# A change to a kernel

A Trainium2 kernel in raw Bass. Each change is traced through the code before it is run; then its result is given, and at the end why.

## The inputs

From the reference program:

~~~python
D_MODEL = 1024
BATCH = 1
SEQ = 1024
DEPTH = 1
DEC_BATCH = 1
DEC_SEQ = 32
PAST_LEN = 512
CHUNK = 64
HEAD_DIM = 64
FOX_HEADS = 8
SWA_HEADS = 8
SWA_KV_HEADS = 2
SWA_GROUP = SWA_HEADS // SWA_KV_HEADS
WINDOW = 128
WIN_CHUNKS = WINDOW // CHUNK
NUM_BUCKETS = 32
MAX_DISTANCE = 128
D_FF = 2816
CONV_W = 3
Q_BLOCK = 128
RMS_EPS = 1e-6
FORGET_BIAS_INIT = 3.0
FOX_W = FOX_HEADS * HEAD_DIM
SWA_W = SWA_HEADS * HEAD_DIM
SWA_KV_W = SWA_KV_HEADS * HEAD_DIM
IN_W = 3 * FOX_W + FOX_HEADS + SWA_W + 2 * SWA_KV_W + 2 * D_MODEL
SCALE = HEAD_DIM ** -0.5
kernel_name = 'hybrid_fox_swa_convffn_stream'
_drawn_inputs = setup_inputs
def setup_inputs(seed: int = 0) -> dict:
    key = jax.random.key(seed)
    ks = jax.random.split(key, 24)
    def nrm(k, shape, scale):
        return jax.random.normal(k, shape, jnp.float32) * scale
    return {
        'x_prompt': nrm(ks[0], (BATCH, SEQ, D_MODEL), 1.0),
        'x_sample': nrm(ks[1], (DEC_BATCH, DEC_SEQ, D_MODEL), 1.0),
        'cache_fox_k': nrm(ks[2], (DEPTH, DEC_BATCH, PAST_LEN, FOX_HEADS, HEAD_DIM), 1.0),
        'cache_fox_v': nrm(ks[3], (DEPTH, DEC_BATCH, PAST_LEN, FOX_HEADS, HEAD_DIM), 1.0),
        'cache_fox_logf': jax.nn.log_sigmoid(FORGET_BIAS_INIT + nrm(ks[4], (DEPTH, DEC_BATCH, PAST_LEN, FOX_HEADS), 1.0)),
        'cache_swa_k': nrm(ks[5], (DEPTH, DEC_BATCH, WINDOW, SWA_KV_HEADS, HEAD_DIM), 1.0),
        'cache_swa_v': nrm(ks[6], (DEPTH, DEC_BATCH, WINDOW, SWA_KV_HEADS, HEAD_DIM), 1.0),
        'state_ffn_conv': nrm(ks[7], (DEPTH, DEC_BATCH, CONV_W - 1, D_FF), 1.0),
        'rel_bias': nrm(ks[8], (NUM_BUCKETS, SWA_HEADS), 0.5),
        'norm_mix_pre': 1.0 + nrm(ks[9], (DEPTH, D_MODEL), 0.05),
        'norm_mix_post': 1.0 + nrm(ks[10], (DEPTH, D_MODEL), 0.05),
        'norm_ffn_pre': 1.0 + nrm(ks[11], (DEPTH, D_MODEL), 0.05),
        'norm_ffn_post': 1.0 + nrm(ks[12], (DEPTH, D_MODEL), 0.05),
        'w_in': nrm(ks[13], (DEPTH, D_MODEL, IN_W), D_MODEL ** -0.5),
        'fox_f_bias': FORGET_BIAS_INIT + nrm(ks[14], (DEPTH, FOX_HEADS), 0.5),
        'swa_sinks': nrm(ks[15], (DEPTH, SWA_HEADS), 0.5),
        'w_proj_fox': nrm(ks[16], (DEPTH, FOX_W, D_MODEL), FOX_W ** -0.5),
        'w_proj_swa': nrm(ks[17], (DEPTH, SWA_W, D_MODEL), SWA_W ** -0.5),
        'w_o': nrm(ks[18], (DEPTH, D_MODEL, D_MODEL), D_MODEL ** -0.5),
        'w_up': nrm(ks[19], (DEPTH, D_MODEL, 2 * D_FF), D_MODEL ** -0.5),
        'conv_w': nrm(ks[20], (DEPTH, CONV_W, D_FF), CONV_W ** -0.5),
        'conv_b': nrm(ks[21], (DEPTH, D_FF), 0.02),
        'w_down': nrm(ks[22], (DEPTH, D_FF, D_MODEL), D_FF ** -0.5),
    }
def setup_inputs(seed=0):
    import zlib
    import numpy as np
    out = dict(_drawn_inputs(seed))
    spreads = {}
    factors = {'swa_sinks': 8.0, 'conv_b': 4.812}
    for name, (base, spread) in spreads.items():
        noise = np.random.default_rng([zlib.crc32(name.encode()), seed]).standard_normal(out[name].shape)
        drawn = base * np.exp(spread * noise) if base else spread * noise
        out[name] = jnp.asarray(drawn.astype(out[name].dtype))
    for name, factor in factors.items():
        out[name] = (out[name] * factor).astype(out[name].dtype)
    return out
~~~

## The kernel

This version passes the check below. Parts that the changes do not touch are left out, as marked.

~~~python
import numpy as np
import concourse.bass as bass
from concourse import mybir
F32 = mybir.dt.float32
F32R = mybir.dt.float32r
ALU = mybir.AluOpType
ACT = mybir.ActivationFunctionType
AX = mybir.AxisListType
P = 128
D = 1024
KT = D // P
SEQ, DEC, PAST, WIN = 1024, 32, 512, 128
TOK = SEQ + DEC
NT = SEQ // P
HD = 64
# ... lines 16 to 33 left out
SLABS = [("f", 0)]
# ... lines 35 to 49 left out
SLAB = {name: n for n, name in enumerate(SLABS)}
S_F, S_WF = SLAB["f", 0], SLAB["wf", 0]
KEYS = [SLAB["fk", pair] for pair in range(PAIRS)] + [SLAB["sk", 0]]
VALUES = [SLAB["fv", pair] for pair in range(PAIRS)] + [SLAB["sv", 0]]
FILL = [SLAB["gate", gate] for gate in (0, 3, 5, 7)]
QUERIES = [SLAB["fq", pair] for pair in range(PAIRS)] + [SLAB["sq", 0]]
S_WS, S_FFN = SLAB["ws", 0], len(SLABS)
# ... lines 57 to 63 stand in the diff
HK = FT // 2
DOWN = ["P1", "P2", "P5", "P6", "P7", "P4", "P3"]
N_STEPS = HK * len(DOWN)
NOP, NRA, NRB, NIN = 4, 5, 6, 10
GROUP = 3
BANK_X, BANK_Y = (6, 7, 0, 1), (2, 4, 5, 3)
PRODUCT_BANKS = dict(P1=BANK_X, P2=BANK_X, P5=BANK_Y, P6=BANK_Y, P7=BANK_X, P4=BANK_X, P3=BANK_Y)
FRESH = ("P1", "P5", "P7")
RING_A, RING_B = ["P2", "P7", "P4", "P3"], ["P2", "P5", "P6", "P7", "P4", "P3"]
SUMS_A, SUMS_B = ["P5", "P6", "P7", "P3"], ["P5", "P6", "P7", "P4"]
SAMPLE = dict(P1=(BANK_Y[3], 0), P2=(BANK_Y[3], HK), P5=(BANK_X[3], 0), P3=(BANK_X[0], HK))
FINAL = [4, 5, 6, 7, NT, 0, 1, 2, 3]
LOADS = [(p, x, k) for p, x, k in [("P1", "AB"[i % 2], i // 2) for i in range(2 * HK)]]
LOADS += [("P2", "AB"[i % 2], i // 2) for i in range(2 * NRA)]
LOADS += [("P5", "A21", k) for k in range(HK)]
for k in range(NRA, HK):
    LOADS += [("P2", "A", k), ("P2", "B", k)]
    LOADS += [("P5", "A22", j) for j in (2 * (k - NRA), 2 * (k - NRA) + 1) if j < HK]
LOADS += [(p, "B", k) for p in ("P5", "P6") for k in range(HK)]
LOADS += [(p, "AB"[i % 2], i // 2) for p in ("P7", "P4", "P3") for i in range(2 * HK)]
# ... lines 84 to 86 left out
assert S_FFN % NSPL == 0
# ... lines 88 to 99 left out
def program(nc, x_prompt, x_sample, cache_fox_k, cache_fox_v, cache_fox_logf, cache_swa_k, cache_swa_v,
# ... lines 101 to 127 left out
    raw, _ = place("raw", [P, NRAW, KT, P])
    ring_h, _ = place("ring_h", [P, NSPL, KT, P], F32R)
    ring_l, _ = place("ring_l", [P, NSPL, KT, P], F32R)
# ... lines 131 to 241 left out
    HALF = 512
    BLOCK = 4 * HALF
    o_mh, o_ml, o_rh, o_rl = R3, R3 + 4 * KT * TOK, R1 - 24 * D, R1 - 12 * D
    o_raw = o_rh - 8 * D
    def block(name, offset, dt=F32):
        return place(name, [P, HALF], dt, offset=offset)[0]
# ... lines 248 to 254 stand in the diff
    a11_at = [o_raw_u, o_raw_v] + [strip(0, k, 0) for k in range(4)] + [o_tb[0] + BLOCK * i for i in range(4)]
    w1_at = [o_raw_u + BLOCK, o_raw_v + BLOCK] + [strip(1, k, 0) for k in range(4)]
    w1_at += [o_tb[0] + BLOCK * i for i in range(4, 8)]
    a11_at, w1_at = a11_at + [strip(0, 4, 0)], w1_at + [strip(1, 4, 0)]
    a21_at = [strip(lo, k, 1) for lo in range(2) for k in range(4)] + [strip(1, 7, 1)]
    a21_at += [ring_part(0, "P5"), ring_part(1, "P5")]
    a22_at = [o_tb[2] + BLOCK * i for i in range(8)] + [strip(1, k, 1) for k in (4, 5, 6)]
    ra_at = [strip(0, 6, 0), strip(1, 6, 0), strip(0, 7, 0), strip(1, 7, 0), ring_part(0, "P4")]
    o_ysm = o_tb[1]
    rb_at = [o_ysm + 8 * FT * DEC + BLOCK * i for i in range(5)] + [ring_part(1, "P4")]
    assert rb_at[4] + BLOCK <= o_tb[2] and len(ra_at) == NRA and len(rb_at) == NRB
    op_at = [[o_sw4 + BLOCK * i for i in range(4)],
             [ring_part(0, "P1"), ring_part(1, "P1"), ring_part(0, "P6"), ring_part(1, "P6")],
             [ring_part(0, "P2"), ring_part(1, "P2"), ring_part(0, "P7"), ring_part(1, "P7")],
             [o_t1f + BLOCK * i for i in range(4)]]
# ... lines 270 to 280 left out
    c11 = [block(f"c11_{t}", o_c + BLOCK * t) for t in range(4)]
    s5 = [block(f"s5_{t}", o_c + BLOCK * (4 + t)) for t in range(4)]
    assert o_c + 8 * BLOCK <= R2
    tlt, o2 = place("tlt", [FT, 4, P], offset=R2)
    z1 = block("z1", o2 + 2048)
    h0 = block("h0", o2 + 2048 + BLOCK)
    o2 = o2 + 2048 + 2 * BLOCK
    g5 = [block(f"g5_{t}", o2 + BLOCK * t) for t in range(4)]
    assert o2 + 4 * BLOCK <= o_t1f
# ... lines 290 to 299 left out
    sem = nc.alloc_semaphore
# ... lines 301 to 303 left out
    raw_in = [sem(f"raw_in{i}") for i in range(NRAW)]
    slab_split = sem("slab_split")
    x_in = [sem(f"x_in{i}") for i in range(NT + 1)]
    chunk_full = sem("chunk_full")
# ... lines 308 to 362 left out
    x1_out = [sem("x1_out0"), sem("x1_out1")]
    xt_in = [sem("xt_in0"), sem("xt_in1")]
    g_in = [sem("g_in0"), sem("g_in1")]
    conv_done = sem("conv_done")
    gelu_done = sem("gelu_done")
# ... lines 368 to 373 stand in the diff
    t_sum = [sem(f"t_sum{i}") for i in range(4)]
    t_hi = [sem(f"t_hi{i}") for i in range(4)]
    t_ready = [sem(f"t_ready{i}") for i in range(4)]
    y_done = sem("y_done")
# ... lines 378 to 425 left out
    def plain_done(f, i):
        return len(PLAIN_ORDER) * f + i + 1
    def product_done(f, name, c):
        return len(PLAIN_ORDER) * PLAIN + 14 * (f - PLAIN) + 2 * PRODUCTS.index(name) + c + 1
    UP_ALL = product_done(FT - 1, "P3", 1)
    def plain_evicted(f, kind_, t, c):
        return len(PLAIN_ORDER) * f + PLAIN_ORDER.index((kind_, t, c)) + 1
    def act_evicted(f, what, c):
        return len(PLAIN_ORDER) * PLAIN + 4 * (f - PLAIN) + dict(p1=0, c11=2)[what] + c + 1
    def dve_evicted(f, what, c):
        return 10 * (f - PLAIN) + 2 * ["u2", "u3", "c22", "c21", "c12"].index(what) + c + 1
    def blocks_made(f, name):
        return 7 * (f - PLAIN) + PRODUCTS.index(name) + 1
# ... lines 439 to 443 left out
    def wait_room(eng, what):
        if what == "raw_u":
            eng.wait_ge(w_ready, blocks_made(FT - 1, "P2"))
        elif what == "raw_v":
            eng.wait_ge(w_ready, blocks_made(FT - 1, "P4"))
        elif what == "sw4":
            eng.wait_ge(w_ready, blocks_made(FT - 1, "P3"))
        else:
            eng.wait_ge(up_full, product_done(FT - 1, what, 1))
# ... lines 453 to 467 left out
        return dict(p1=0, z1=4, c11=5, h0=9, s5=10)[what] + t + 1
    def dve_out(what, t=0):
        return dict(z1=0, g=1, c22=5, c21=9, h1=13, c12=14)[what] + t + 1
# ... lines 471 to 476 left out
    def wait_out_rooms(eng):
        eng.wait_ge(up_full, UP_ALL)
        eng.wait_ge(up_dve, dve_evicted(FT - 1, "c12", 1))
        eng.wait_ge(y_done, FT)
# ... lines 481 to 500 left out
    CHUNKS = len(owner)
# ... lines 502 to 617 left out
    with nc.Block() as block:
        def flat(slot):
            return slot.rearrange("p k c -> p (k c)")
        @block.sync
        def _(sp):
            def load(n, count_expr, dst, src):
                sp.wait_ge(slab_split, count_expr)
                sp.dma_start(dst, src).then_inc(raw_in[n % NRAW], 16)
            def slab_load(n):
                wait(sp, slab_split, n - NRAW + 1)
# ... lines 628 to 630 left out
                sp.dma_start(dst, src).then_inc(raw_in[n % NRAW], 16)
# ... lines 632 to 655 left out
            def up_load(f, j):
                n = S_FFN + 2 * f + j
                if f == 0:
                    sp.wait_ge(slab_split, n - NRAW + 1)
                elif f - 1 < PLAIN:
                    sp.wait_ge(slab_split, n - NRAW + 1)
                else:
                    sp.wait_ge(w_ready, blocks_made(f - 1, ("P2", "P4")[j]))
                sp.dma_start(raw[:, n % NRAW], cols(wup, j * FF + f * P)).then_inc(raw_in[n % NRAW], 16)
            def y_store(f):
                sp.wait_ge(y_done, f + 1)
                sp.dma_start(d_y[f], conv[f % 2][:, :]).then_inc(y_out[f % 2], 16)
            def down_load(name, x, k):
# ... lines 669 to 672 left out
                f = {("P1", "A"): k, ("P2", "A"): HK + k, ("P5", "A21"): k, ("P5", "A22"): HK + k, ("P4", "A"): HK + k,
                     ("P3", "A"): HK + k}.get((name, x))
                if f is None:
                    r, e = {("P1", "B"): (k, 0), ("P2", "B"): (HK + k, 0), ("P5", "B"): (k, 1), ("P6", "B"): (HK + k, 1),
                            ("P7", "A"): (k, 1), ("P7", "B"): (HK + k, 1), ("P4", "B"): (HK + k, 0),
                            ("P3", "B"): (HK + k, 1)}[name, x]
                    src = wd[P * r:P * r + P, HALF * e:HALF * e + HALF]
                else:
                    sp.wait_ge(y_out[f % 2], 16 * (f // 2 + 1))
                    t = x in ("A21", "A22") or name == "P4"
                    src = d_y[f][:, HALF * t:HALF * t + HALF]
                if name == "P1":
                    wait_room(sp, "raw_u" if k == 0 else "raw_v" if k == 1 else "P1" if k < 6 else "P6" if k < 10 else "P2")
                    dst = (a11 if x == "A" else w1)[k]
                elif x == "A21":
                    wait_room(sp, "P5" if k < 8 else "P3")
                    dst = a21[k]
                elif x == "A22":
                    wait_room(sp, "P4" if k < 8 else "P3")
                    dst = a22[k]
                elif x == "A":
                    j = HK * RING_A.index(name) + k
                    dst = ra[j % NRA]
                    if j < NRA:
                        wait_room(sp, "P4" if j == 4 else "P2")
                    else:
                        p, kk = divmod(j - NRA, HK)
                        sp.wait_ge(b_ready if RING_A[p] == "P7" else a_ready, step(RING_A[p], kk) + 1)
                else:
                    j = HK * RING_B.index(name) + k
                    dst = rb[j % NRB]
                    if j < NRB:
                        wait_room(sp, "P4" if j == 5 else "P7")
                    else:
                        p, kk = divmod(j - NRB, HK)
                        if RING_B[p] in ("P5", "P6"):
# ... lines 709 to 712 left out
            def sample_load(i):
# ... lines 714 to 716 left out
                wait_room(sp, "P2")
                sp.dma_start(ysr[i][:, :, :], d_y[f:f + HK].rearrange("f p c -> p f c")[:, :, SEQ + GAP:]).then_inc(ysr_in, 16)
            up_load(0, 0)
            up_load(0, 1)
            up_load(1, 0)
            up_load(1, 1)
# ... lines 723 to 735 stand in the diff
                    sample_load(0)
                if load == ("P5", "A21", 0):
                    y_store(FT - 2)
                if load == ("P2", "A", NRA):
                    y_store(FT - 1)
# ... lines 741 to 744 left out
            sp.wait_ge(sum_a, sum_a_made("P7", HK - 1))
# ... lines 746 to 761 left out
            sp.wait_ge(kv_out, 64 * (PAIRS + 1))
        def weight_block(f, name):
            n = S_FFN + 2 * f
            ru, rv = flat(raw[:, n % NRAW]), flat(raw[:, (n + 1) % NRAW])
            x = dict(P1=ru[:, 0:512], P2=ru[:, 512:1024], P4=rv[:, 512:1024], P5=sw4[:, 0, :], P6=sw4[:, 1, :],
# ... lines 767 to 773 stand in the diff
        @block.gpsimd
        def _(pool):
            order = Order(pool, pool_seq)
            order.link(nc.gpsimd.memset(zero, 0.0))
            order.link(nc.gpsimd.memset(power, -0.5))
            def split(src, high, low):
                order.link(nc.gpsimd.tensor_tensor(high, src, zero.to_broadcast(list(src.shape)), ALU.add))
                nc.gpsimd.tensor_tensor(low, src, high.bitcast(F32), ALU.subtract).then_inc(slab_split, 1)
            def ring_split(n):
                split(flat(raw[:, n % NRAW]), flat(ring_h[:, n % NSPL]), flat(ring_l[:, n % NSPL]))
# ... lines 784 to 798 left out
            for n in range(S_FFN):
                pool.wait_ge(raw_in[n % NRAW], 16 * (n // NRAW + 1))
                name, k = SLABS[n]
                if name != "wo":
                    if n >= NSPL:
                        pool.wait_ge(chunk_full, slab_end(S_WS if SLABS[n] == ("ws", 3) else n - NSPL))
                    if n == S_F:
                        high, src = ring_h[:, n, :, 0:FLOW], raw[:, n, :, 0:FLOW]
                        order.link(nc.gpsimd.tensor_tensor(high, src, zero.rearrange("p (k c) -> p k c", c=1)
                                                           .to_broadcast([P, KT, FLOW]), ALU.add))
                        nc.gpsimd.tensor_tensor(ring_h[:, n, :, FLOW:FLOW + HEADS], src[:, :, 0:HEADS],
                                                high[:, :, 0:HEADS].bitcast(F32), ALU.subtract).then_inc(slab_split, 1)
                    else:
                        ring_split(n)
                    if n < 3:
                        pre_scales((range(3, 5), range(5, 7), range(7, 9))[n])
                else:
                    pool.wait_ge(wo_high, k + 1)
                    if k == KT - 1:
                        for e in range(2):
                            pool.wait_ge(m_sum, 3 * KT - 3 + e)
                            cols_e = slice(512 * e, 512 * e + 512)
                            nc.gpsimd.tensor_tensor(wo_last_l[e][:, :], flat(raw[:, n % NRAW])[:, cols_e],
                                                    wo_last_h[:, cols_e].bitcast(F32), ALU.subtract
                                                    ).then_inc(slab_split if e else wo_half, 1)
                        continue
                    nc.gpsimd.tensor_tensor(wo[k][:, 1, :], flat(raw[:, n % NRAW]), wo[k][:, 0, :].bitcast(F32),
                                            ALU.subtract).then_inc(slab_split, 1)
            for t in range(NT + 1):
                mix_scales(t)
                if t % 2 and t // 2 < 2:
                    n = S_FFN + t // 2
                    pool.wait_ge(raw_in[n % NRAW], 16 * (n // NRAW + 1))
                    pool.wait_ge(chunk_full, CHUNKS)
                    ring_split(n)
# ... lines 834 to 846 stand in the diff
                    pool.wait_ge(raw_in[(n + i) % NRAW], 16 * ((n + i) // NRAW + 1))
                ru, rv = flat(raw[:, n % NRAW]), flat(raw[:, (n + 1) % NRAW])
                order.link(nc.gpsimd.tensor_tensor(sw4[:, 0, :], rv[:, 0:512], rv[:, 512:1024], ALU.add))
                order.link(nc.gpsimd.tensor_tensor(sw4[:, 1, :], sw4[:, 0, :], ru[:, 0:512], ALU.subtract))
                nc.gpsimd.tensor_tensor(sw4[:, 2, :], ru[:, 0:512], rv[:, 0:512], ALU.subtract)
                nc.gpsimd.tensor_tensor(sw4[:, 3, :], ru[:, 512:1024], sw4[:, 1, :], ALU.subtract).then_inc(sums_made, 1)
            def weight_lows(f):
                for i, name in enumerate(PRODUCTS):
                    pool.wait_ge(w_high, 7 * (f - PLAIN) + i + 1)
                    h, l, x = weight_block(f, name)
                    nc.gpsimd.tensor_tensor(l, x, h.bitcast(F32), ALU.subtract).then_inc(w_ready, 1)
            for f in range(1, PLAIN):
# ... lines 859 to 862 left out
            for f in range(PLAIN, FT):
# ... lines 864 to 902 left out
        def _(pe):
# ... lines 904 to 911 left out
            def dense_chunk(n, c, k_tiles=KT, xh=ht_h, xl=ht_l, col=0, q=None):
                q = position(n, c) if q is None else q
                pe.wait_ge(slab_split, n + 1)
# ... lines 915 to 922 left out
                mm.then_inc(chunk_full, 1)
# ... lines 924 to 932 left out
            def dense_half(n, c, i):
                q = position(n, c)
                if i == 0:
                    pe.wait_ge(slab_split, n + 1)
# ... lines 937 to 941 left out
                if i:
                    mm.then_inc(chunk_full, 1)
            def forget_dense(c):
                q = position(S_F, c)
                pe.wait_ge(slab_split, S_F + 1)
# ... lines 947 to 953 left out
                mm.then_inc(chunk_full, 1)
# ... lines 955 to 1168 left out
            for i in range(3 * KT):
# ... lines 1170 to 1173 left out
                pe.wait_ge(slab_split, n + 1)
# ... lines 1175 to 1182 left out
                mm.then_inc(chunk_full, 1)
# ... lines 1184 to 1189 left out
            for t in range(NT + 1):
# ... lines 1191 to 1194 left out
                for e in range(2):
                    wait(pe, mix_free, 2 * t + e - 5)
                    cols_e = slice(512 * e, 512 * e + 512)
                    for k in range(KT):
# ... lines 1199 to 1201 left out
                        elif t == 0 and (e == 0 or last):
                            pe.wait_ge(slab_split, SLAB["wo", k] + 1)
# ... lines 1204 to 1210 left out
            def plain_products(f):
                for i, (kind_, t, c) in enumerate(PLAIN_ORDER):
# ... lines 1213 to 1226 left out
                    pe.wait_ge(slab_split, n + 1)
# ... lines 1228 to 1231 left out
                    mm.then_inc(up_full, 1)
            def half_product(f, name, c, b, xh, xl, fresh_bank):
# ... lines 1234 to 1238 left out
                mm.then_inc(up_full, 1)
# ... lines 1240 to 1348 left out
            for k in range(HK - GROUP, HK):
                wait_operands(step("P3", k))
# ... lines 1351 to 1354 left out
                    mm = step_tile("P3", k, t)
                mm.then_inc(tile_full, 1)
        @block.scalar
        def _(act):
            order = Order(act, act_seq)
            cp = ACT.Copy
            def copy(out, in_, scale=1.0):
                return nc.scalar.activation(out, in_, cp, scale=scale)
# ... lines 1363 to 1375 left out
            def forget_lows(c):
                q = position(S_F, c)
                act.wait_ge(chunk_full, q + 1)
                copy(ls1[:, CH * c:CH * c + CH], bank[q % 3][FLOW:FLOW + HEADS, 0:CH]).then_inc(forget_low, 1)
# ... lines 1380 to 1398 left out
            def fold_low(v, w):
                act.wait_ge(pv_full, v + 1)
                wait(act, pv_free, v)
                copy(otmp[0:HD, 0:w], bank[7][HD:P, 0:w]).then_inc(pv_low, 1)
            def gate_store(i, c):
                j = 3 * i + c
                q = first_chunk[SLAB["gate", i]] + c
                act.wait_ge(chunk_full, q + 1)
                wait(act, gate_out[j % 2], 16 * (j // 2))
                copy(gst[:, j % 2, :], bank[q % 3][:, 0:CH]).then_inc(freed_act, 1)
                act.wait_ge(freed_act, reads["act"][q + 1])
                act.dma_start(d_gate[i][:, CH * c:CH * c + CH], gst[:, j % 2, :]).then_inc(gate_out[j % 2], 16)
            def query_highs(n, c, q_out, h0, sample):
                t0, w, d = split_tokens(c)
                q = first_chunk[n] + c
                act.wait_ge(chunk_full, q + 1)
# ... lines 1415 to 1418 left out
                copy(q_out[HD:P, h0 + 1, t0:t0 + w], b[HD:P, 0:w], SCALE).then_inc(hi_done, 1)
# ... lines 1420 to 1446 left out
            def head_queries(p, h):
# ... lines 1448 to 1452 left out
                copy(qf[HD * h:HD * h + HD, h, :], q[HD * h:HD * h + HD, 0:SEQ], SCALE).then_inc(qhi, 1)
            def head_values(p, h):
                act.wait_ge(kv_rows, 2 * p + 2)
                wait(act, pv_full, (p - 1) * V_PAIR + V_PAIR // 2 * (h + 1))
                copy(vhl[:, :, h, 0:HD], rowsn[:, 0:NT, HD * h:HD * h + HD]).then_inc(vhi, 1)
            def out_high(i):
                act.wait_ge(pv_free, V_PAIR * (i + 1))
                copy(ot_h[:, i, 0:SEQ], ot32[:, i, 0:SEQ]).then_inc(ot_high, 1)
            def sw_out_high(i):
                act.wait_ge(pv_free, V_SW + (NT if i < 2 else len(SWU)))
                copy(ot_h[:, i, 0:SEQ], ot32[:, i, 0:SEQ]).then_inc(ot_high, 1)
# ... lines 1464 to 1596 left out
            for s in range(SW_STEPS):
                if s == NT - 1:
                    act.wait_ge(freed_dve, reads["dve"][slab_end(SLAB["sq", 3])])
                    copy(qs[:, PAIRS + 2, :], ktn[:, SEQ:TOK], SCALE)
                    copy(qs[:, PAIRS + 3, :], vqn[:, SEQ:TOK], SCALE).then_inc(hi_done, 1)
# ... lines 1602 to 1644 left out
            def merge_high(i):
                j, c = divmod(i, 3)
                act.wait_ge(m_sum, i + 1)
                copy(m_h[:, j, CH * c:CH * c + CH], merge_bank(i)[:, 0:CH]).then_inc(mh_done, 1)
            W_HIGHS = [1, 3, 5, 9, 12, 15, 18, 21]
            def out_weight_high(k):
                n = SLAB["wo", k]
                act.wait_ge(raw_in[n % NRAW], 16 * (n // NRAW + 1))
                high = wo_last_h[:, :] if k == KT - 1 else wo[k][:, 0, :]
                copy(high, flat(raw[:, n % NRAW])).then_inc(wo_high, 1)
            for s in range(2):
                act.wait_ge(gate_out[s], 16 * (23 - s))
            act.wait_ge(chunk_full, first_chunk[S_WS])
# ... lines 1658 to 1673 left out
            act.wait_ge(chunk_full, CHUNKS)
# ... lines 1675 to 1699 left out
            def gelu(f):
                act.wait_ge(conv_done, f + 1)
                nc.scalar.activation(conv[f % 2][:, :], conv[f % 2][:, :], ACT.Gelu_apprx_tanh).then_inc(gelu_done, 1)
            def u_free(f):
                wait(act, conv_done, f - 1)
            def plain_evict(f, i):
                kind_, t, c = PLAIN_ORDER[i]
                act.wait_ge(up_full, plain_done(f, i))
# ... lines 1708 to 1712 left out
                if kind_ == "v" and i == 2:
                    wait(act, y_done, f - 1)
                for o, x, w in pieces(t, c):
                    dst = uext[:, f % 2, GAP + o:GAP + o + w] if kind_ == "u" else uv[f % 2][:, o:o + w]
                    ins = copy(dst, bank[b][:, x:x + w])
                ins.then_inc(up_act, 1)
            def weight_high(f, name):
                if name == "P1":
                    n = S_FFN + 2 * f
                    act.wait_ge(raw_in[n % NRAW], 16 * (n // NRAW + 1))
                if name == "P6":
                    act.wait_ge(sums_made, f - PLAIN + 1)
                if name == "P4":
                    n = S_FFN + 2 * f + 1
                    act.wait_ge(raw_in[n % NRAW], 16 * (n // NRAW + 1))
# ... lines 1728 to 1739 stand in the diff
                    act.wait_ge(up_full, plain_done(PLAIN - 1, 7))
                    copy(m_h[:, 0:4, HB:TOK], t1f[:, :, :]).then_inc(t_hi[i], 1)
                else:
                    g = {2: 0, 3: 1, 0: 2}[i]
                    copy(tb[g][0][:, :, :], tb[g][2][:, :, :]).then_inc(t_hi[i], 1)
            def p1_out(f, c):
                act.wait_ge(up_full, product_done(f, "P1", c))
                if f > PLAIN:
                    act.wait_ge(up_dve, dve_evicted(f - 1, "c21", c))
                copy(p1s[:, CB * c:CB * c + CB], bank[c][:, 0:CB]).then_inc(up_act, 1)
            def c11_out(f, c):
                act.wait_ge(up_full, product_done(f, "P2", c))
                if c == 0:
                    u_free(f)
                copy(uext[:, f % 2, GAP + CB * c:GAP + CB * c + CB], bank[c][:, 0:CB]).then_inc(up_act, 1)
            def operand_highs(s):
# ... lines 1756 to 1761 left out
                else:
                    wait_room(act, ("sw4", "P6", "P7")[s])
# ... lines 1764 to 1767 left out
                copy(o[0][:, :], raw_a(name, k)[:, :]).then_inc(a_high, 1)
# ... lines 1769 to 1772 left out
                copy(o[2][:, :], raw_b(name, k)[:, :]).then_inc(b_high, 1)
            def sample_high(i):
                act.wait_ge(ysr_in, 16 * (i + 1))
                act.wait_ge(up_full, product_done(FT - 1, "P7", 1))
                copy(ysm[:, HK * i:HK * i + HK, 0:DEC], ysr[i][:, :, :]).then_inc(ysm_high, 1)
            def move_out(name, dst):
                for t in range(4):
                    wait_tile(act, name, t)
                    copy(dst[t][:, :], bank[PRODUCT_BANKS[name][t]][:, :]).then_inc(act_moved, 1)
            def move_sample(name, dst):
                wait_tile(act, name, 3)
                copy(dst[0:2 * DEC, :], bank[SAMPLE[name][0]][0:2 * DEC, :]).then_inc(act_moved, 1)
# ... lines 1785 to 1794 left out
                square(t, e, 10 + t)
                nc.scalar.activation(stat[0:r, 40 + t:41 + t], stat[0:r, 10 + t:11 + t], ACT.Identity,
                                     bias=stat[0:r, 50 + t:51 + t]).then_inc(fin_eps, 1)
            for s in range(2):
                act.wait_ge(x1_out[s], 16 * (5 - s))
# ... lines 1800 to 1831 stand in the diff
                c11_out(f, 0)
# ... lines 1833 to 1842 stand in the diff
            operand_highs(2)
            operand_highs(3)
            gelu(FT - 1)
            for s in range(4, N_STEPS):
                operand_highs(s)
# ... lines 1848 to 1850 left out
                if (name, k) == ("P2", 2):
                    wait_out_rooms(act)
                    move_out("P1", p1b)
                    move_sample("P1", z1)
                if (name, k) == ("P5", 2):
                    move_out("P2", c11)
                    move_sample("P2", h0)
                if (name, k) == ("P6", 2):
                    move_out("P5", s5)
                if name == "P4" and k == 3:
                    act.wait_ge(sum_a, sum_a_made("P7", HK - 1))
                    copy(jks[0][0:DEC, :], h0[DEC:2 * DEC, :]).then_inc(fin_fold, 1)
                if name == "P4" and 3 <= k < 7:
                    first_square(k - 3, 0)
                if name == "P4" and 7 <= k:
                    act.wait_ge(dve_moved, dve_out("c22", k - 7))
                    first_square(k - 3, 1)
                if name == "P3" and 3 <= k < 7:
                    act.wait_ge(dve_moved, dve_out("c21", k - 3))
                    second_square(k + 1, 0)
                if name == "P3" and k == 7:
# ... lines 1872 to 1874 left out
            copy(jks[1][0:DEC, :], z1[DEC:2 * DEC, :]).then_inc(fin_fold, 1)
# ... lines 1876 to 1881 left out
        def _(dve):
# ... lines 1883 to 1898 left out
            def copy_chunk(dst, q, c):
                dve.wait_ge(chunk_full, q + 1)
# ... lines 1901 to 1983 left out
            def head_key_lows(p, h, half):
                f = 2 * p + h
                dve.wait_ge(khi, f + 1)
                lo = slice(HD * h, HD * h + HD)
# ... lines 1988 to 2144 left out
            for j in range(KT):
# ... lines 2146 to 2148 left out
                for c in range(3):
                    q = first_chunk[S_WF] + 3 * j + c
                    dve.wait_ge(chunk_full, q + 1)
# ... lines 2152 to 2300 left out
            for i in range(3 * KT):
# ... lines 2302 to 2305 left out
                dve.wait_ge(chunk_full, q + 1)
# ... lines 2307 to 2345 left out
            dve.wait_ge(up_full, 1)
# ... lines 2347 to 2350 left out
            def conv_taps(f, taps):
                x, o = uext[:, f % 2], conv[f % 2]
                W2 = TOK + GAP
                if 0 in taps:
                    wait(dve, y_out[f % 2], 16 * (f // 2))
                    dve.wait_ge(up_act, plain_evicted(f, "v", 1, 1) if f < PLAIN else act_evicted(f, "c11", 1))
                    link(V.tensor_copy(x[:, SEQ + 2:SEQ + 4].rearrange("p (w a) -> p w a", a=1), cwt[:, 4:6, f:f + 1]))
                    if f >= PLAIN:
                        dve.wait_ge(up_dve, dve_evicted(f, "c12", 1))
                    link(V.tensor_scalar(o[:, :], x[:, 0:W2], cwt[:, 0, f:f + 1], cwt[:, 3, f:f + 1], ALU.mult, ALU.add))
                for w in (1, 2):
                    if w in taps:
                        link(V.scalar_tensor_tensor(o[:, :], x[:, w:w + W2], cwt[:, w, f:f + 1], o[:, :], ALU.mult, ALU.add))
                if 2 in taps:
                    V.tensor_copy(tails[:, 0:2, f:f + 1], x[:, SEQ:SEQ + 2].rearrange("p (w a) -> p w a", a=1))
                    V.tensor_copy(tails[:, 2:4, f:f + 1], x[:, TOK + 2:TOK + 4].rearrange("p (w a) -> p w a", a=1)
                                  ).then_inc(conv_done, 1)
            def gated(f):
                dve.wait_ge(gelu_done, f + 1)
                if f >= PLAIN:
                    dve.wait_ge(up_dve, dve_evicted(f, "c21", 1))
                V.tensor_tensor(conv[f % 2][:, :], conv[f % 2][:, :], uv[f % 2][:, :], ALU.mult).then_inc(y_done, 1)
# ... lines 2373 to 2387 left out
            def other_tokens():
                t3 = tb[1][2][:, :, :]
                link(V.tensor_tensor(t3, m_h[:, 4:8, HB:TOK].bitcast(F32), m_h[:, 0:4, HB:TOK].bitcast(F32), ALU.subtract))
                link(V.tensor_tensor(t3, t3, m_l[:, 4:8, HB:TOK].bitcast(F32), ALU.add))
                V.tensor_tensor(t3, t3, m_l[:, 0:4, HB:TOK].bitcast(F32), ALU.subtract).then_inc(t_sum[3], 1)
            def token_low(i):
                dve.wait_ge(t_hi[i], 1)
                if i == 1:
                    V.tensor_tensor(m_l[:, 0:4, HB:TOK], t1f[:, :, :], m_h[:, 0:4, HB:TOK].bitcast(F32), ALU.subtract
                                    ).then_inc(t_ready[i], 1)
                else:
                    g = {2: 0, 3: 1, 0: 2}[i]
                    V.tensor_tensor(tb[g][1][:, :, :], tb[g][2][:, :, :], tb[g][0][:, :, :].bitcast(F32), ALU.subtract
                                    ).then_inc(t_ready[i], 1)
            def u_sum(f, what, c):
                dve.wait_ge(up_full, product_done(f, dict(u2="P6", u3="P7")[what], c))
                dve.wait_ge(up_act, act_evicted(f, "p1", c))
                if f > PLAIN:
                    dve.wait_ge(up_dve, dve_evicted(f - 1, dict(u2="c12", u3="c22")[what], c))
# ... lines 2407 to 2409 left out
            def out_sum(f, what, c):
                name, b, x, t = dict(c22=("P5", 4, u3s, 1), c21=("P4", 2, p1s, 0), c12=("P3", 4, u2s, 1))[what]
                dve.wait_ge(up_full, product_done(f, name, c))
# ... lines 2413 to 2419 left out
            def operand_sums(s):
                name, k = DOWN[s // HK], s % HK
                if name == "P5":
                    wait_landed(dve, "P5", "A21", k)
                    wait_landed(dve, "P5", "A22", k)
                    V.tensor_tensor(a22[k][:, :], a21[k][:, :], a22[k][:, :], ALU.add).then_inc(sum_a, 1)
                    wait_landed(dve, "P5", "B", k)
                    dve.wait_ge(b_ready, step("P1", k) + 1)
                    V.tensor_tensor(w1[k][:, :], rb[(HK * RING_B.index("P5") + k) % NRB][:, :], w1[k][:, :], ALU.subtract
                                    ).then_inc(sum_b, 1)
                if name == "P6":
                    dve.wait_ge(a_ready, step("P5", k) + 1)
                    V.tensor_tensor(a22[k][:, :], a22[k][:, :], a11[k][:, :], ALU.subtract).then_inc(sum_a, 1)
                    wait_landed(dve, "P6", "B", k)
                    dve.wait_ge(b_ready, step("P5", k) + 1)
                    V.tensor_tensor(w1[k][:, :], rb[(HK * RING_B.index("P6") + k) % NRB][:, :], w1[k][:, :], ALU.subtract
                                    ).then_inc(sum_b, 1)
                if name == "P7":
                    dve.wait_ge(sum_a, sum_a_made("P5", k))
                    V.tensor_tensor(a21[k][:, :], a11[k][:, :], a21[k][:, :], ALU.subtract).then_inc(sum_a, 1)
                    wait_landed(dve, "P7", "A", k)
                    wait_landed(dve, "P7", "B", k)
                    V.tensor_tensor(raw_b("P7", k)[:, :], raw_b("P7", k)[:, :],
                                    ra[(HK * RING_A.index("P7") + k) % NRA][:, :], ALU.subtract).then_inc(sum_b, 1)
                if name == "P4":
                    wait_landed(dve, "P4", "B", k)
                    dve.wait_ge(sum_b, sum_b_made("P6", k))
                    V.tensor_tensor(raw_b("P4", k)[:, :], raw_b("P4", k)[:, :], w1[k][:, :], ALU.subtract).then_inc(sum_b, 1)
                if name == "P3":
                    wait_landed(dve, "P3", "A", k)
                    dve.wait_ge(sum_a, sum_a_made("P6", k))
                    V.tensor_tensor(raw_a("P3", k)[:, :], raw_a("P3", k)[:, :], a22[k][:, :], ALU.subtract).then_inc(sum_a, 1)
# ... lines 2452 to 2458 left out
            def sample_low(i):
                dve.wait_ge(ysm_high, i + 1)
                f = slice(HK * i, HK * i + HK)
                V.tensor_tensor(ysm[:, f, DEC:2 * DEC], ysr[i][:, :, :], ysm[:, f, 0:DEC].bitcast(F32), ALU.subtract
# ... lines 2463 to 2490 stand in the diff
                out_sum(f, "c21", 0)
                out_sum(f, "c21", 1)
                if f + 1 == FT:
                    operand_lows(2)
# ... lines 2495 to 2500 stand in the diff
                for t in range(4):
                    wait_tile(dve, name, t)
                    V.tensor_tensor(dst[t][:, :], bank[PRODUCT_BANKS[name][t]][:, :], src[t][:, :], ALU.add
                                    ).then_inc(dve_moved, 1)
# ... lines 2505 to 2518 left out
            for s in range(4, N_STEPS):
# ... lines 2520 to 2525 left out
                if (name, k) == ("P2", 3):
# ... lines 2527 to 2529 left out
                if (name, k) == ("P6", 2):
                    dve.wait_ge(act_moved, act_out("z1"))
                    wait_tile(dve, "P5", 3)
                    V.tensor_tensor(z1[0:2 * DEC, :], bank[SAMPLE["P5"][0]][0:2 * DEC, :], z1[0:2 * DEC, :], ALU.add
                                    ).then_inc(dve_moved, 1)
                if (name, k) == ("P7", 2):
                    dve.wait_ge(act_moved, act_out("p1", 3))
                    add_out("P6", g5, p1b)
                if (name, k) == ("P4", 2):
                    dve.wait_ge(h_made, 4)
                    add_out("P7", g5, g5)
                if (name, k) == ("P3", 2):
                    add_out("P4", s5, s5)
                    dve.wait_ge(fin_in, 16)
                if (name, k) == ("P4", 6):
                    fold(0)
                if name == "P3" and 7 <= k:
                    final_rows(k - 7)
            dve.wait_ge(sample_full, 1)
            V.tensor_tensor(z1[0:2 * DEC, :], bank[SAMPLE["P3"][0]][0:2 * DEC, :], z1[0:2 * DEC, :], ALU.add
                            ).then_inc(dve_moved, 1)
            fold(1)
            for t in range(4):
                wait_tile(dve, "P3", t)
                V.tensor_tensor(p1b[t][:, :], bank[PRODUCT_BANKS["P3"][t]][:, :], p1b[t][:, :], ALU.add
# ... lines 2555 to 2600 left out
~~~

## The check

Each version is built for the chip and then run in the instruction-level simulator with its race detector on. The run must end, and the outputs must be finite and agree with the reference within bounds. A version can fail by a data race, a semaphore race, a deadlock, NaN or inf, wrong values, a read of memory that it has not written, or a refusal by the build. The simulator fills memory that was never written with NaN and refuses most reads of bytes that still belong to an earlier tile.

## Change 1, to the kernel above

~~~diff
--- before.py
+++ after.py
@@ -57,7 +57,8 @@
 NRAW, NSPL = 2, 3
 HB = TOK // 2
 CB = HB // 2
-PLAIN = 3
+PLAIN = 2
+SLOT = dict(P1=2, P6=3, P2=4, P7=5, P5=0, P4=1, P3=6)
 PRODUCTS = ["P1", "P6", "P2", "P7", "P5", "P4", "P3"]
 PLAIN_ORDER = [("u", 0, 0), ("u", 0, 1), ("v", 0, 0), ("v", 0, 1), ("u", 1, 0), ("v", 1, 0), ("u", 1, 1), ("v", 1, 1)]
 GAP = 2
@@ -248,7 +249,7 @@
     def strip(lo, k, t):
         return (o_ml if lo else o_mh) + 4 * (k * TOK + t * HB)
     def ring_part(lo, name):
-        return (o_rl if lo else o_rh) + BLOCK * dict(P1=0, P2=1, P6=2, P4=3, P7=4, P5=5)[name]
+        return (o_rl if lo else o_rh) + BLOCK * SLOT[name]
     o_tb = [R1 + 32 * HB * i for i in range(3)]
     o_raw_u = o_raw + 4 * D * (S_FFN % NRAW)
     o_raw_v = o_raw + 4 * D * ((S_FFN + 1) % NRAW)
@@ -368,6 +369,7 @@
     up_full = sem("up_full")
     up_act = sem("up_act")
     up_dve = sem("up_dve")
+    plain_highs = sem("plain_highs")
     w_high = sem("w_high")
     w_ready = sem("w_ready")
     sums_made = sem("sums_made")
@@ -723,13 +725,13 @@
             for f in range(PLAIN - 1):
                 up_load(f + 2, 0)
                 up_load(f + 2, 1)
-            for f in range(PLAIN - 1):
-                y_store(f)
             for f in range(PLAIN - 1, FT - 2):
                 for j in range(2):
                     up_load(f + 2, j)
                     if j == 0 and f >= PLAIN:
                         y_store(f - 1)
+                if f == PLAIN - 1:
+                    y_store(0)
             y_store(FT - 3)
             for i, load in enumerate(LOADS):
                 if i == 2 * HK:
@@ -767,7 +769,7 @@
                      P7=sw4[:, 2, :], P3=sw4[:, 3, :])[name]
             return slot(name)[0].rearrange("p k c -> p (k c)"), slot(name)[1].rearrange("p k c -> p (k c)"), x
         def slot(name):
-            i = dict(P1=0, P2=1, P6=2, P4=3, P7=4, P5=5, P3=6)[name]
+            i = SLOT[name]
             if i == 6:
                 return ws_h[:, :, :], ws_l[:, :, :]
             return tuple(w[:, i // 2, 4 * (i % 2):4 * (i % 2) + 4, :] for w in (ring_h, ring_l))
@@ -834,13 +836,9 @@
             def plain_slabs(f):
                 for j in range(2):
                     n = S_FFN + 2 * f + j
-                    pool.wait_ge(raw_in[n % NRAW], 16 * (n // NRAW + 1))
-                    if n - NSPL >= S_FFN:
-                        g, i = divmod(n - NSPL - S_FFN, 2)
-                        pool.wait_ge(up_full, plain_done(g, (6, 7)[i]))
-                    else:
-                        pool.wait_ge(chunk_full, CHUNKS)
-                    ring_split(n)
+                    pool.wait_ge(plain_highs, 2 * (f - 1) + j + 1)
+                    nc.gpsimd.tensor_tensor(flat(ring_l[:, n % NSPL]), flat(raw[:, n % NRAW]),
+                                            flat(ring_h[:, n % NSPL]).bitcast(F32), ALU.subtract).then_inc(slab_split, 1)
             def weight_sums(f):
                 n = S_FFN + 2 * f
                 for i in range(2):
@@ -1728,12 +1726,20 @@
                 if f > PLAIN:
                     act.wait_ge(up_full, product_done(f - 1, name, 1))
                 else:
-                    act.wait_ge(up_full, dict(P1=plain_done(PLAIN - 2, 7), P2=plain_done(PLAIN - 2, 7),
-                                              P6=plain_done(PLAIN - 1, 6), P4=plain_done(PLAIN - 1, 6),
-                                              P7=plain_done(PLAIN - 1, 7), P5=plain_done(PLAIN - 1, 7),
+                    act.wait_ge(up_full, dict(P1=plain_done(PLAIN - 2, 7), P6=plain_done(PLAIN - 2, 7),
+                                              P2=plain_done(PLAIN - 1, 6), P7=plain_done(PLAIN - 1, 6),
+                                              P5=plain_done(PLAIN - 1, 7), P4=plain_done(PLAIN - 1, 7),
                                               P3=plain_done(PLAIN - 1, 7))[name])
                 h, _, x = weight_block(f, name)
                 copy(h, x).then_inc(w_high, 1)
+            def plain_high(i):
+                n = S_FFN + 2 + i
+                act.wait_ge(raw_in[n % NRAW], 16 * (n // NRAW + 1))
+                if i:
+                    act.wait_ge(up_full, plain_done(0, 6))
+                else:
+                    act.wait_ge(chunk_full, CHUNKS)
+                copy(ring_h[:, n % NSPL], raw[:, n % NRAW]).then_inc(plain_highs, 1)
             def token_high(i):
                 act.wait_ge(t_sum[i], 1)
                 if i == 1:
@@ -1800,32 +1806,31 @@
             for f in range(PLAIN):
                 for i in range(len(PLAIN_ORDER)):
                     plain_evict(f, i)
+                    if f == 0 and i == 2:
+                        plain_high(0)
                     if f == 0 and i == 4:
                         mix_high(NT)
-                    if f == 1 and i == 1:
+                    if f == 0 and i == 6:
+                        plain_high(1)
+                    if f == 1 and i == 2:
                         token_high(2)
-                    if f == 1 and i == 3:
-                        gelu(0)
+                    if f == 1 and i == 4:
+                        weight_high(PLAIN, "P1")
+                        weight_high(PLAIN, "P6")
                     if f == 1 and i == 5:
                         token_high(0)
-                    if f == 2 and i == 1:
+                    if f == 1 and i == 7:
+                        weight_high(PLAIN, "P2")
                         token_high(3)
-                    if f == 2 and i == 3:
-                        gelu(1)
-                    if f == PLAIN - 1 and i == 4:
-                        weight_high(PLAIN, "P1")
-                    if f == PLAIN - 1 and i == 6:
-                        weight_high(PLAIN, "P6")
-                        weight_high(PLAIN, "P2")
-                    if f == PLAIN - 1 and i == 7:
-                        for name in PRODUCTS[3:]:
-                            weight_high(PLAIN, name)
+                        weight_high(PLAIN, "P7")
             for f in range(PLAIN, FT):
                 more = f + 1 < FT
                 p1_out(f, 0)
                 p1_out(f, 1)
                 if f == PLAIN:
                     token_high(1)
+                    for name in PRODUCTS[4:]:
+                        weight_high(f, name)
                 if more:
                     weight_high(f + 1, "P1")
                     weight_high(f + 1, "P6")
@@ -1833,10 +1838,12 @@
                 c11_out(f, 1)
                 if more:
                     weight_high(f + 1, "P2")
-                gelu(f - 1)
+                gelu(0 if f == PLAIN else f - 1)
                 if more:
                     for name in PRODUCTS[3:]:
                         weight_high(f + 1, name)
+                if f == PLAIN:
+                    gelu(f - 1)
             operand_highs(0)
             operand_highs(1)
             sample_high(0)
@@ -2463,28 +2470,28 @@
                                 ).then_inc(ysm_ready, 1)
             first_tokens()
             last_tokens()
-            conv_taps(0, (0, 1, 2))
             token_low(2)
+            other_tokens()
             token_low(0)
-            other_tokens()
-            gated(0)
-            conv_taps(1, (0, 1, 2))
             token_low(3)
-            gated(1)
+            token_low(1)
             for f in range(PLAIN, FT):
-                conv_taps(f - 1, (0, 1))
+                if f > PLAIN:
+                    conv_taps(f - 1, (0, 1))
                 u_sum(f, "u2", 0)
                 u_sum(f, "u2", 1)
-                conv_taps(f - 1, (2,))
-                if f == PLAIN:
-                    token_low(1)
+                conv_taps(*((0, (0, 1, 2)) if f == PLAIN else (f - 1, (2,))))
                 u_sum(f, "u3", 0)
                 u_sum(f, "u3", 1)
+                if f <= PLAIN + 1:
+                    gated(f - PLAIN)
+                    dve.wait_ge(y_done, f - PLAIN + 1)
                 out_sum(f, "c22", 0)
                 out_sum(f, "c22", 1)
                 if f + 1 == FT:
                     operand_lows(0)
-                gated(f - 1)
+                if f > PLAIN:
+                    gated(f - 1)
                 if f + 1 == FT:
                     operand_lows(1)
                     sample_low(0)
@@ -2495,6 +2502,8 @@
                     operand_lows(3)
                 out_sum(f, "c12", 0)
                 out_sum(f, "c12", 1)
+                if f == PLAIN:
+                    conv_taps(f - 1, (0, 1, 2))
             conv_taps(FT - 1, (0, 1, 2))
             gated(FT - 1)
             def add_out(name, dst, src):
~~~

### Trace

1. Hunks in order.
- H1: `PLAIN` 3 to 2; new `SLOT` map.
- H2, H5: `ring_part` and `slot` use `SLOT`; moves weight blocks and `a21_at`, `ra_at`, `rb_at`, `op_at`.
- H3: semaphore `plain_highs`.
- H4: SP issues `y_store(0)` behind the `up_load(3, j)`.
- H6: Pool `plain_slabs` writes only `ring_l`, waits on `plain_highs`.
- H7: first-tile waits of `weight_high` remapped; new ACT `plain_high` writes `ring_h`.
- H8, H9: ACT order of `token_high`, `weight_high`, `gelu`.
- H10, H11: DVE order of `conv_taps`, `gated`, `token_low`; new `y_done` wait.

2. Slots. `S_FFN % NSPL == 0`, so slabs u0, v0, u1, v1 sit in ring slots 0, 1, 2, 0. `SLOT` puts P5, P4 in slot 0, P1, P6 in slot 1, P2, P7 in slot 2. P1 and P6 wait on `plain_done(0, 7)` = 8, the last v0 product. P2 and P7 wait on `plain_done(1, 6)` = 15, the last u1 product. P5 and P4 wait on 16, the last v1 product. All match. The down-projection rooms are named through `ring_part(lo, name)` and waited on by the same name, so they follow the map.

3. `plain_high`. i = 0 writes slot 2 after `raw_in` and `chunk_full >= CHUNKS`, the waits of the removed Pool branch (n − 3 < `S_FFN`). i = 1 writes slot 0 after `plain_done(0, 6)` = 7, the last u0 product. An ACT copy into an F32R destination already occurs in `weight_high` into the same `ring_h`; shapes are [P, KT, P] on both sides. Pool waits for `plain_highs` 1 and 2, which carry the `raw_in` and slot waits. The raw slot is refilled after `slab_split`, which Pool raises after ACT has read. These close.

4. SP. For f = 1, `up_load(3, j)` has f − 1 = 2, not below `PLAIN`, so it waits on `w_ready >= blocks_made(2, "P2")` = 3 and `blocks_made(2, "P4")` = 6. Then `y_store(0)` needs `y_done >= 1`; f = 2 stores y1 after `up_load(4, 0)`, which needs `w_ready >= 10`. Each y is stored once.

5. DVE `gated` sequence. f = 2: `gated(0)`; f = 3: `gated(1)` then `gated(2)`; f = 4: `gated(3)`. `y_done` counts 1, 2, 3, 4 in order. Convolutions: conv 0 inside f = 2, conv 1 at its end, conv 2 in f = 3. ACT `gelu`: 0 and 1 in f = 2, 2 in f = 3. The counts are consistent.

6. Can the f = 2 trip close a cycle? ACT order: `token_high(2)`, high P1, P6, `token_high(0)`, P2, `token_high(3)`, P7, `p1_out(2, 0..1)`, `token_high(1)`, P5, P4, P3. DVE runs `token_low(2)`, `other_tokens`, `token_low(0)`, `(3)`, `(1)`, then `u_sum(2, "u2", 0)`. `token_low(1)` needs `token_high(1)`, behind `p1_out(2, 1)`, which needs only P1 products. If P1 reads `tb[0]` (`t_ready[2]`, the earliest made), there is no cycle; the PE waits at lines 1234 to 1346 are left out. `weight_high(3, "P1")` needs `raw_in` from `up_load(3, 0)`, hence `w_ready >= 3`, supplied by highs P1, P6, P2 already issued. `weight_high(3, "P6")` needs `sums_made >= 2`, hence `up_load(3, 1)` and `w_ready >= 6`; P5, P4 highs come earlier on ACT. `weight_high(2, "P6")` needs `weight_sums(2)`, hence v2 loaded after `slab_split` of v1, which follows `plain_high(1)`. All satisfiable.

7. `c11_out(2, 0)` waits `u_free(2)` = `conv_done >= 1`. DVE reaches `conv_taps(0, ...)` after `u_sum(2, "u2", c)`, which needs P6 products and `p1_out`, both earlier. Does P2 need the banks of P1 (bank[c])? They are freed by `p1_out`. Conv 0 needs `plain_evicted(0, "v", 1, 1)` = 8, met. No cycle. `gelu(0)` follows; `gated(0)` follows `u3`, which needs P7 products only. `gelu(1)` sits after `weight_high(3, P7, P5, P4, P3)`, which wait on the tile-2 products through P3. Those products need banks freed by DVE `c22`, behind `gated(0)` only. Conv 1 follows `c12` of tile 2, needing P3. `gelu(1)` is reached; closed.

8. `uext` write-after-read. `uext[:, 1]` holds u1 until conv 1 reads it at the end of f = 2. Tile 3 writes `uext[:, 1]` in `c11_out(3, 0)` after `conv_done >= 2`, and in DVE `c12` after the `y_done >= 2` wait, which implies `conv_done >= 2`. For slot 0: DVE `out_sum(2, "c12")` comes after conv 0, with `y_done >= 1` waited, which implies `conv_done >= 1`. Closed.

9. `uv` write-after-read. `out_sum(2, "c22")` writes `uv[0]` after `gated(0)` read v0; the new `y_done >= 1` wait orders it. At f = 3, `gated(1)` reads `uv[1]`, then `y_done >= 2`, then `c22` writes it. In f = 4, `c22` writes `uv[0]` after `gated(2)` in f = 3; lines 2413 to 2419 are left out. `gated(f)` for plain tiles reads `uv` after `gelu_done`, which derives from a conv that waited on `up_act`. In `plain_evict`, `wait(act, y_done, f - 1)` is 0 or less for f < 2. Closed as printed.

10. `conv` buffers. Conv 2 at the start of f = 3 writes `conv[0]` after `y_out[0] >= 16`. SP issues `y_store(0)` after `up_load(3, 1)` and `y_done >= 1`; both met in tile 2. Conv 3 (f = 4) waits `y_out[1] >= 16`: `y_store(1)` follows `up_load(4, 0)`, `w_ready >= 10`, needing high (3, P2), issued in ACT f = 2. Fine. In f = 3 `gated(1)` needs `gelu_done >= 2`, from the end of ACT f = 2; `u_sum(3, "u2")` earlier needs `p1_out(3)`, after `gelu(1)`, which needs conv 1 already done. No cycle.

11. Token writes. `token_high(1)` overwrites `m_h[:, 0:4, HB:TOK]` after `plain_done(1, 7)` and `t_sum[1]`. `other_tokens` reads it; ACT passed `token_high(3)` with `t_sum[3]` earlier, which orders it. `token_low(1)` overwrites `m_l` after `t_hi[1]`, inheriting both. `other_tokens` now directly follows `token_low(2)`: it writes `tb[1][2]`, the other touches `tb[0]`, disjoint. Whether `tb`, `p1s`, `sw4` or `ws_h` overlap memory still in use earlier is decided by left-out placements; `token_high(2)` now waits at f = 1, i = 2, later than its old place at i = 1.

12. `weight_sums(2)` writes `sw4` one tile earlier; its guard lies in lines 859 to 862, left out. The `plain_slabs` call there runs as `plain_slabs(1)` only. Removed Pool waits all reappear on ACT.

13. Weighing. No printed line shows a cycle, an unordered access or an illegal operand. The riskiest new accesses are the `c22` write to `uv[f % 2]` right after the late `gated`, closed by `dve.wait_ge(y_done, f - PLAIN + 1)`, and the `plain_high(1)` write to slot 0, closed by `plain_done(0, 6)`. Remaining risk lies in left-out PE waits and buffer aliasing. The forecast is a pass.

Verdict before the run: it passes the check (chance of passing: 62 in 100).

### Result

The version passed the check. It also gave the right result on a Trainium2 chip.

## Why change 1 passed

A near version failed with a data race:

~~~text
RaceCondition: Single-core race (core 0)
WRITE(uv0_154) without proper synchronization with prior op READ(uv0_154) which is DVE instruction #1364, but this WRITE is only synchronized with DVE instructions through #1363.
Prior Instruction I-18682 : DVE TensorTensor wait:S[gelu_done]>=1 out=[dt.float32@conv0_156_set:[[1058, 128], [1, 1058]]] in=[dt.float32@conv0_156_set:[[1058, 128], [1, 1058]], dt.float32@uv0_154_set:[[1058, 128], [1, 1058]]] op=AluOpType.mult  update:S[y_done]++1
[cut]
~~~

From that version to this one:

~~~diff
--- before.py
+++ after.py
@@ -2486,4 +2486,5 @@
                 if f <= PLAIN + 1:
                     gated(f - PLAIN)
+                    dve.wait_ge(y_done, f - PLAIN + 1)
                 out_sum(f, "c22", 0)
                 out_sum(f, "c22", 1)
~~~

The change makes the first gates run late: `gated(0)` in the trip f = 2 and `gated(1)` in f = 3 now stand directly in front of `out_sum(f, "c22", 0)`. `gated` reads `uv[f % 2]`, and the message shows a write of `uv0_154` behind that read. The reader I-18682 has `wait:S[gelu_done]>=1` and `update:S[y_done]++1`, which is `gated(0)`. The writer is cut from the message; it is likely the `c22` sum of tile 2, the next DVE work, since it was synchronized through #1363 and the read is #1364.

`dve.wait_ge(y_done, f - PLAIN + 1)` supplies it: 1 at f = 2, after `gated(0)`; 2 at f = 3, after `gated(1)`, which reads `uv[1]` (that race: not run). Before the change `gated(0)` and `gated(1)` stood in front of the loop, and each `gated(f - 1)` inside it followed a `c22` of the other parity, about a trip before the next `c22` write of its own buffer; the guard in `out_sum` is left out.

The Trainium skill, "VectorE: DVE Perf Modes", measures staleness for a same-engine read after a write; for a write after a read it gives no measurement, so harm on a chip without the line is not run.

The trace in hindsight. Step 9 decided it: it named the `c22` write to `uv[0]` behind the late `gated(0)` and closed it with the `y_done` wait, the hazard the near version hit. No step's conclusion is shown false. One clause of step 2 is wrong by the printed lines: not every ring room is waited on by its own name, since `a21[9]` and `a21[10]` lie in the P5 blocks and `down_load` waits there on P3. P3 comes later in `PRODUCTS`, so the rooms are free all the same. Step 9 took the destination of `out_sum` from left-out lines; the message supports it. Steps 6 and 7 rested on left-out PE waits and operand assignments, step 8 on the unprinted destination of `c12`, steps 11 and 12 on left-out placements and the `sw4` guard. The pass settles these for the simulator's run: no cycle, no aliasing race, and the f = 4 write of `uv[0]` after `gated(2)` is ordered.

To carry over. When a reorder in raw Bass puts a reader of a double-buffered tile directly before the next writer of the same parity on the same engine, check that the writer waits on the reader's completion semaphore with the right count for each shifted trip, or that an explicit drain stands between the two.
